# A change to a kernel

A Trainium2 kernel in raw Bass. Each change is traced through the code before it is run; then its result is given, and at the end why.

## The inputs

From the reference program:

~~~python
D_MODEL = 1024
BATCH = 1
SEQ = 512
DEPTH = 2
N_A = (DEPTH + 1) // 2
N_B = DEPTH - N_A
GLA_HEADS = 4
QK_DIM = D_MODEL // 2
V_DIM = D_MODEL
DK = QK_DIM // GLA_HEADS
DV = V_DIM // GLA_HEADS
GATE_RANK = 16
GATE_NORMALIZER = 16.0
CHUNK = 64
A_IN_DIM = 2 * QK_DIM + V_DIM + GATE_RANK + V_DIM
SB_HEADS = 16
SB_HEAD_DIM = D_MODEL // SB_HEADS
SB_DIM = SB_HEADS * SB_HEAD_DIM
Q_BLOCK = 128
N_GROUPS = 4
EXPERTS_PER_GROUP = 4
N_EXPERTS = N_GROUPS * EXPERTS_PER_GROUP
TOP_K = 2
D_EXPERT = D_MODEL // 2
RMS_EPS = 1e-6
kernel_name = "yoco_gla_stickbreaking_hmoe"
_drawn_inputs = setup_inputs
def setup_inputs(seed: int = 0) -> dict:
    key = jax.random.key(seed)
    ks = iter(jax.random.split(key, 32))
    f32 = jnp.float32
    def nrm(shape, scale):
        return jax.random.normal(next(ks), shape, f32) * scale
    def gain(shape):
        return 1.0 + 0.01 * jax.random.normal(next(ks), shape, f32)
    D = D_MODEL
    return {
        "x": jax.random.normal(next(ks), (BATCH, SEQ, D), f32),
        "a_norm": gain((N_A, D)),
        "a_w_in": nrm((N_A, D, A_IN_DIM), D ** -0.5),
        "a_w_gk2": nrm((N_A, GATE_RANK, QK_DIM), GATE_RANK ** -0.5),
        "a_b_gk2": nrm((N_A, QK_DIM), 0.01),
        "a_o_norm": gain((N_A, DV)),
        "a_w_out": nrm((N_A, V_DIM, D), V_DIM ** -0.5),
        "kv_norm": gain((D,)),
        "w_kv": nrm((D, 2 * SB_DIM), D ** -0.5),
        "b_norm": gain((N_B, D)),
        "b_w_q": nrm((N_B, D, SB_DIM), D ** -0.5),
        "b_w_out": nrm((N_B, SB_DIM, D), SB_DIM ** -0.5),
        "m_norm": gain((DEPTH, D)),
        "m_w_group": nrm((DEPTH, D, N_GROUPS), D ** -0.5),
        "m_b_group": nrm((DEPTH, N_GROUPS), 0.01),
        "m_w_expert": nrm((DEPTH, D, N_EXPERTS), D ** -0.5),
        "m_b_expert": nrm((DEPTH, N_EXPERTS), 0.01),
        "m_w_gate": nrm((DEPTH, N_EXPERTS, D, D_EXPERT), D ** -0.5),
        "m_w_up": nrm((DEPTH, N_EXPERTS, D, D_EXPERT), D ** -0.5),
        "m_w_down": nrm((DEPTH, N_EXPERTS, D_EXPERT, D), D_EXPERT ** -0.5),
        "final_norm": gain((D,)),
    }
def setup_inputs(seed=0):
    import zlib
    import numpy as np
    out = dict(_drawn_inputs(seed))
    spreads = {}
    factors = {'a_b_gk2': 3.748,
     'kv_norm': 4.57,
     'b_norm': 7.94,
     'm_b_group': 2.79,
     'm_b_expert': 3.998,
     'final_norm': 5.898}
    for name, (base, spread) in spreads.items():
        noise = np.random.default_rng([zlib.crc32(name.encode()), seed]).standard_normal(out[name].shape)
        drawn = base * np.exp(spread * noise) if base else spread * noise
        out[name] = __import__('jax').numpy.asarray(drawn.astype(out[name].dtype))
    for name, factor in factors.items():
        out[name] = (out[name] * factor).astype(out[name].dtype)
    return out
~~~

## The kernel

This version passes the check below. Parts that the changes do not touch are left out, as marked.

~~~python
from contextlib import ExitStack
import concourse.bass as bass
import numpy as np
from concourse import mybir
F32 = mybir.dt.float32
F32R = mybir.dt.float32r
BF16 = mybir.dt.bfloat16
I32 = mybir.dt.int32
U32 = mybir.dt.uint32
ALU = mybir.AluOpType
ACT = mybir.ActivationFunctionType
AX = mybir.AxisListType
P = 128
D = 1024
T = 512
NT = T // P
KT = D // P
EPS = 1e-6
LAYERS = 2
GH, DK, DV, RANK, CHUNK = 4, 128, 256, 16, 64
# ... lines 21 to 24 left out
NCH = T // CHUNK
# ... lines 26 to 30 left out
ZC = 5 * T // 2
# ... lines 32 to 45 left out
BK = 4
BN = 512
BW = BK * BN
RAW, PAIR_SLOTS = 4, 6
SPLIT = 2
A_BLOCKS = 16
E_BLOCKS = 6
L_BLOCKS = A_BLOCKS + NE * E_BLOCKS
# ... lines 54 to 58 left out
        for ins in instructions:
# ... lines 60 to 62 left out
def trunk(nc, x, a_norm, a_w_in, a_w_gk2, a_b_gk2, a_o_norm, a_w_out, kv_norm, w_kv, b_norm, b_w_q,
          b_w_out, m_norm, m_w_group, m_b_group, m_w_expert, m_b_expert, m_w_gate, m_w_up, m_w_down,
          final_norm, out):
    with ExitStack() as ctx:
# ... lines 67 to 70 left out
        rows = nc.dram_tensor("normed_rows", [T, D], F32).ap()
        row_quarters = rows.rearrange("t (q c) -> (t q) c", q=4)
        table = nc.dram_tensor("output_table", [ROWS, D], F32).ap()
        h = sb("h", [P, NT, D])
        with nc.sbuf_tensor("xn_r", [P, NT * D], F32R) as xn_r:
            pass
        xn = sb("xn", [P, NT, D])
        with nc.sbuf_tensor("xT_f", [P, 4, BW], F32) as xT_f:
            pass
        xT_hi = sb("xT_hi", [P, KT, T], F32R)
        xT_lo = sb("xT_lo", [P, KT, T], F32R)
        raw = sb("raw", [P, RAW, BW])
        with nc.sbuf_tensor("w_f", [P, 4, BW], F32) as w_f:
# ... lines 84 to 86 left out
        with nc.sbuf_tensor("s_f", [P, 2 * ZC], F32) as s_f:
# ... lines 88 to 91 left out
        gain = sb("gain", [P, D])
        with nc.sbuf_tensor("pad_r", [P, 14336 + DV], F32R) as pad_r:
            pass
        with nc.sbuf_tensor("pad_b", [P, 2 * (14336 + DV)], BF16) as pad_b:
            pass
        pad = sb("pad", [P, 14336 + DV])
# ... lines 98 to 101 left out
        before = sb("before", [P, P], BF16)
# ... lines 103 to 113 left out
        rstd = sb("rstd", [P, 16])
        decay = sb("decay", [P, GH, NCH])
# ... lines 116 to 125 left out
        raw_slots = [raw[:, s, :] for s in range(RAW)]
        hi_slots, lo_slots = ([w[:, s, :] for s in range(SPLIT)] for w in (w_hi, w_lo))
        pair_slots = [t[:, 2 * n:2 * n + 2, :] for t in (raw, w_f, xT_f) for n in range(2)]
        pair_slots.append(xn[:, :, :].rearrange("p (b i) n -> p b (i n)", b=2))
        for layer in range(LAYERS):
# ... lines 131 to 135 left out
        gate = region(6144, 2048).rearrange("p (h t) -> p h t", h=GH)
        lrT = pad[0:RANK, 4096:4096 + T]
        wgk2 = pad[0:RANK, 4096 + T:4096 + 2 * T]
        v = region(8192, 4096).rearrange("p (i n) -> p i n", i=NT)
# ... lines 140 to 146 stand in the diff
        rawf = raw[:, 0:2, :].rearrange("p s n -> p (s n)")
        wt = rawf[:, 0:5 * T]
        zt = [rawf[:, 5 * T:7 * T], rawf[:, 7 * T:8 * T], gain[:, :]]
        zt_first = xn[:, 0, :]
# ... lines 151 to 153 left out
        xg = pad[0:CAP, 3072:3072 + D]
        sil2, hid2, y2 = region(4096, 3 * P), region(4608, 3 * P), region(5120, 6 * P)
        xe = [s_f[:, ZC * n:ZC * n + KT * CAP].rearrange("p (k c) -> p k c", k=KT) for n in range(2)]
        he = [s_f[:, n:n + BK * CAP].rearrange("p (k c) -> p k c", k=BK) for n in (ZC + KT * CAP, KT * CAP)]
        sil = pad[0:CAP, 4096:4096 + F]
        hid = pad[0:CAP, 4608:4608 + F]
        y_sb = pad[0:CAP, 8192:8192 + D]
# ... lines 161 to 163 left out
        y_rows = [xn[:, i, :] for i in range(NT)] + [region(D * i, D) for i in range(NT)]
# ... lines 165 to 200 left out
        hT = [region(9216 + D * n, D) for n in range(2)]
# ... lines 202 to 208 left out
        ps = ctx.enter_context(nc.psum_tensor("ps", [P, 8, 512], F32))
# ... lines 210 to 215 left out
        A = sems("gains_loaded small_loaded hi_done act_chain ssq_done rs_first xT_hi_done panel_out lr_hi_done first_hi bc_out "
                 "gate_ln gate_exp ktok_out half_squared o_squared xn_scaled router_exp z_exp z_ln "
                 "weights_done oT_hi_done hT_out router_loaded rows_stored")
        V = sems("lo_done first_lo dve_chain gains_out qk_out lr_ready ms_ready diag_ready xn_ready xT_lo_done h_half gates_in "
                 "gate_abs gate_cum q_dec k_inv gate_toend k_toend att_out state_done og_ready r_ready hT_half "
                 "group_diff second_diff sel_ready places_ready tokens_ready quads_ready pos_ready last_list combined rstd_ready z_abs L_done L_lo_done oT_lo_done")
        M = sems("gains_tr bc_done blk_used xT_tr lr_done gates_done ktok_tr att_done upd_done inter_done out_half hT_tr logits_done "
# ... lines 223 to 238 left out
        ve, se, te, ge = nc.vector, nc.scalar, nc.tensor, nc.gpsimd
# ... lines 240 to 254 left out
        def pair_of(layer, p, g=0):
# ... lines 256 to 262 left out
        def used_before_split(c):
# ... lines 264 to 266 left out
            same = [L_BLOCKS * l + m for l in range(layer + 1) for m in range(A_BLOCKS) if L_BLOCKS * l + m < c]
# ... lines 268 to 275 left out
        streams = [[panel(a_w_in[0], c, k0) for c in a_cols for k0 in halves]
                   + [panel(a_w_out[0], c, k0) for c in (0, BN) for k0 in halves],
                   [panel(w_kv, c, k0) for c in (D, D + BN, 0, BN) for k0 in halves]
                   + [panel(b_w_q[0], c, k0) for c in (0, BN) for k0 in halves]
                   + [panel(b_w_out[0], c, k0) for c in (0, BN) for k0 in halves]]
        def expert_block(layer, kind, e, half):
            w = {"g": m_w_gate, "u": m_w_up, "d": m_w_down}[kind][layer]
            w = w[bass.ds(e, 1), :, :].rearrange("o k n -> (o k) n")
            if kind == "d":
                return w.rearrange("(p h b) n -> p h (b n)", h=2, b=2)[:, half:half + 1, :]
            return w.rearrange("(p h b) n -> p h (b n)", h=2, b=BK)[:, half:half + 1, :]
        def blocks_of(layer):
            return layer * L_BLOCKS + A_BLOCKS
        LOOPS = (NE - 4) // STEPS
        DENSE_LOADS = A_BLOCKS // RAW * 16
        LAST = 4 + E_BLOCKS * (NE - 2)
        Y_STORES = 6
        def out_banks(j, half):
            return ps[:, 4 + 2 * (j % 2) + half, :]
        def h_halves(layer, j, half):
            return 2 * NT * layer + 2 * j + half + 1
        def by_group(t):
            return t.rearrange("p (g c) -> p g c", g=GROUPS)
        def out_halves(layer, j, half):
            at = 2 * half + j if layer == 0 and j < 2 else 2 * j + half
            return 2 * (NT - 1) * layer + at + 1
        def panel_banks(p):
            return slice(4 * (p % 2), 4 * (p % 2) + 4)
# ... lines 304 to 306 left out
        def block_of(part, r, i):
            first = {0: T * r, 1: T * r, 2: 2 * P * r, 3: T * r + 3 * P}[i]
            return slice(first, first + ZW[i])
# ... lines 310 to 317 left out
        def o_of(i):
            return psf[:, 2048 + 1024 * (i % 2):3072 + 1024 * (i % 2)]
# ... lines 320 to 322 left out
        def last_banks(layer, i):
            first = D * i if layer else D * min(i, 1)
            return psf[:, first:first + D]
        XT = [0, NT, None, 2 * NT]
        def tile_banks(turn, i):
            first = D * (i % 2) + (0 if turn == 1 else 2048)
            return psf[:, first:first + D]
# ... lines 330 to 345 left out
        def _(sp):
            def load(src, c):
                layer, n = divmod(c, L_BLOCKS)
                if n >= RAW:
                    sp.wait_ge(V["lo_done"], splits(c - RAW))
                elif layer:
                    sp.wait_ge(M["blk_used"], L_BLOCKS - 10 + 2 * (n // 2 + 1))
                sp.dma_start(raw_slots[raw_slot(c)].rearrange("p (k n) -> p k n", n=src.shape[2]), src).then_inc(raw_of(c)[0], 16)
            def load_pair(layer, p, blocks, g=0):
                B = blocks_of(layer)
                if p == OWN:
                    sp.wait_ge(A["rows_stored"], 16 * NT * (layer + 1))
                elif p > OWN:
                    sp.wait_ge(M["blk_used"], number(B + 2 * (p - PAIR_SLOTS - (p == OWN + 1)) + 2, g))
                elif p < 2:
                    sp.wait_ge(V["lo_done"], splits(B - 3 + 2 * p))
                else:
                    sp.wait_ge(M["blk_used"], B - 2 if p < 4 else B)
                for n, src in enumerate(blocks):
                    sp.dma_start(pair_slots[slot_of(p)][:, n, :].rearrange("p (k n) -> p k n", n=src.shape[2]),
                                 src).then_inc(pair_of(layer, p)[0], 16)
            def load_up(layer, p, e, half, g=0):
                load_pair(layer, p, [expert_block(layer, kind, e, half) for kind in "gu"], g)
            def load_down(layer, p, e, g=0):
                load_pair(layer, p, [expert_block(layer, "d", e, half) for half in (0, 1)], g)
            for i in range(NT):
                sp.dma_start(h[:, i, :], x[0, i * P:(i + 1) * P, :]).then_inc(x_loaded[i], 16)
# ... lines 373 to 375 left out
            with nc.allow_non_contiguous_dma(reason="512 gate biases and 16 columns a row"):
                for dst, src in ((lr_raw[:, :, :], a_w_in[0, :, GK0:GK0 + RANK].rearrange("(k p) r -> p k r", p=P)),
                                 (wgk2, a_w_gk2[0]), (bgk[:, :], a_b_gk2[0].rearrange("(h p) -> p h", p=P)),
                                 (onorm, a_o_norm[0].partition_broadcast(P))):
                    sp.dma_start(dst, src).then_inc(A["small_loaded"], 16)
            for layer in range(LAYERS):
# ... lines 382 to 389 stand in the diff
                B = blocks_of(layer)
                if layer:
                    sp.wait_ge(M["av_done"], PAIRS)
                for half in (0, 1):
                    load_up(layer, half, 0, half)
                def step(e, k, g=0):
# ... lines 396 to 398 left out
                    if isinstance(e, int) and e == 1:
                        sp.wait_ge(E["x_loaded0"], x_loads(layer, 0, -1))
# ... lines 401 to 403 left out
                with sp.Fori(0, LOOPS) as g:
# ... lines 405 to 408 left out
            for i in range(NT):
                if i == 2:
                    sp.wait_ge(A["xn_scaled"], LAYERS + 1)
                else:
                    sp.wait_ge(V["xn_ready"], NT * LAYERS + (1, 3, None, 4)[i])
                sp.dma_start(out[0, i * P:(i + 1) * P, :], xn[:, i, :]).then_inc(out_stored, 16)
            sp.wait_ge(out_stored, 16 * NT)
        @block.scalar
        def _(act):
            def split(c):
                act.wait_ge(*raw_of(c))
                if used_before_split(c):
                    act.wait_ge(M["blk_used"], used_before_split(c))
                hi, raw_block = hi_slots[split_slot(c)], raw_slots[raw_slot(c)]
                if gain_of(c) is None:
                    se.copy(hi, raw_block).then_inc(A["hi_done"], 1)
                    return
                for kk in range(BK):
                    n, cols = KT * gain_of(c) + BK * (c % 2) + kk, slice(BN * kk, BN * (kk + 1))
                    ins = se.activation(hi[:, cols], raw_block[:, cols], ACT.Copy, scale=gainT[:, n:n + 1])
                    if c == 0 and kk < BK - 1:
                        ins.then_inc(A["first_hi"], 1)
                ins.then_inc(A["hi_done"], 1)
            def load_small(pairs, done):
                with nc.allow_non_contiguous_dma(reason="512 gate biases and 20 router columns a row"):
                    for dst, src in pairs:
                        act.dma_start(dst, src).then_inc(done, 16)
# ... lines 436 to 451 left out
            def out_tiles(layer):
                def squares(j, first, last, n):
                    act.wait_ge(V["h_half"], h_halves(layer, j, last // BN - 1))
                    se.activation(xn[:, j, first:last], h[:, j, first:last], ACT.Square,
                                  accum_out=ss[:, n:n + 1]).then_inc(A["half_squared"], 1)
                def hT_out(j, width):
# ... lines 458 to 460 left out
                    se.copy(hT[j % 2][:, 0:width], psf[:, 0:width]).then_inc(A["hT_out"], 1)
                def rows_out(j):
                    act.dma_start(rows[j * P:(j + 1) * P, :], xn[:, j, :]).then_inc(A["rows_stored"], 16)
                for j in range(NT - 1):
                    squares(j, 0, D, j)
                    rsqrt_first(j, j + 1)
                    hT_out(j, D)
# ... lines 468 to 472 left out
                squares(j, BN, D, j + 1)
# ... lines 474 to 476 left out
                se.activation(xn[:, j, :], xn[:, j, :], ACT.Copy, scale=rstd[:, j:NT]).then_inc(A["xn_scaled"], 1)
# ... lines 478 to 483 left out
            def squares_of(event, i):
                wait_h(act, event, i)
                junk = {0: xn[:, i, :], 2: y_rows[2 * i], 4: region(4096 + D * i, D)}[event]
                se.activation(junk, h[:, i, :], ACT.Square, accum_out=ss[:, i:i + 1]).then_inc(A["ssq_done"], 1)
# ... lines 488 to 491 left out
            def tile_hi(turn, i):
                act.wait_ge(M["xT_tr"], XT[turn] + i + 1)
                se.copy(tile_of(xT_hi, i), tile_banks(turn, i).rearrange("p (k t) -> p k t", k=KT)).then_inc(A["xT_hi_done"], 1)
# ... lines 495 to 497 left out
            def panel_out_tokens(p, last_block, dst, func=ACT.Copy):
                act.wait_ge(M["blk_used"], last_block + 1)
                for i in range(NT):
                    ins = se.activation(dst[:, i, :], ps[:, 4 * (p % 2) + i, :], func, scale=rstd[:, i:i + 1])
# ... lines 502 to 508 left out
            act.wait_ge(V["lr_ready"], 1)
            se.copy(lr_hi, lr_raw[:, :, :]).then_inc(A["lr_hi_done"], 1)
# ... lines 511 to 529 left out
            act.wait_ge(V["gate_toend"], 1)
            se.activation(gate, gate, ACT.Exp, scale=1.0 / GATE_NORM).then_inc(A["gate_exp"], 1)
            for n in range(6, 10):
                split(n)
# ... lines 534 to 540 stand in the diff
            se.preload_act_table_set(LN_EXP)
            act.wait_ge(M["ktok_tr"], 1)
            se.copy(gate[:, 0:2, :], ps[:, 0:2, :]).then_inc(A["ktok_out"], 1)
            split(13)
            def o_squares(i):
# ... lines 546 to 557 stand in the diff
            o_squares(0)
            o_squares(1)
            o_first(0)
            o_squares(2)
            o_first(1)
            tile_hi(1, 0)
            o_squares(3)
# ... lines 565 to 574 stand in the diff
                    se.copy(xg_hi[:, 4 * f:4 * f + 4, :],
                            ps[:, 4 + f, 0:4 * CAP].rearrange("p (k c) -> p k c", k=4)).then_inc(S["x_hi"], 1)
            def silu(S, i, reuse=True):
                if reuse:
                    act.wait_ge(S["mul"], i)
                se.activation(sil, ps[0:CAP, 0, :], ACT.Silu).then_inc(S["silu"], 1)
            def h_hi(S, i, out):
                act.wait_ge(S["h_tr"], i + 1)
                se.copy(out, ps[:, 6, 0:BK * CAP].rearrange("p (k c) -> p k c", k=BK)).then_inc(S["h_hi"], 1)
            def silu_of_parts(i, used, g=0, reuse=True):
                act.wait_ge(M["blk_used"], number(used, g))
# ... lines 586 to 589 left out
            def y_out_of_parts(i, used, g=0, stored=None):
                act.wait_ge(M["blk_used"], number(used, g))
                if stored is not None:
                    act.wait_ge(E["y_stored"], 16 * Y_STORES * stored)
                se.copy(y2, psf[:, 1024:1024 + D - 2 * P]).then_inc(E["y_out"], 1)
            def y_out(S, i):
                se.copy(y_sb, psf[0:CAP, 1024:2048]).then_inc(S["y_out"], 1)
            def experts(layer):
# ... lines 598 to 610 left out
                def tile(j):
# ... lines 612 to 614 left out
                    for b, (kind, half) in enumerate((k, f) for k in "gud" for f in (0, 1)):
                        if b:
                            act.wait_ge(W["lo"], 6 * j + b)
                        src = expert_block(layer, kind, e, half)
                        act.dma_start(over_raw.rearrange("p (k n) -> p k n", n=src.shape[2]),
                                      src).then_inc(W["loaded"], 16)
# ... lines 621 to 623 left out
                        se.copy(hi_slots[b % SPLIT], over_raw).then_inc(W["hi"], 1)
# ... lines 625 to 633 left out
                act.wait_ge(M["blk_used"], B + NE * E_BLOCKS)
# ... lines 635 to 665 left out
            def oT_hi(q):
                act.wait_ge(M["av_done"], q + 1)
                se.copy(xT_hi[:, q, :], ps[:, 7, :]).then_inc(A["oT_hi_done"], 1)
# ... lines 669 to 697 left out
            se.activation(xn[:, 2, :], xn[:, 2, :], ACT.Copy, scale=rstd[:, 2:3]).then_inc(A["xn_scaled"], 1)
        @block.vector
        def _(dve):
            link = Chain(dve, V["dve_chain"])
            def split(c):
                if c:
                    dve.wait_ge(A["hi_done"], splits(c))
                lo, hi, raw_block = lo_slots[split_slot(c)], hi_slots[split_slot(c)], raw_slots[raw_slot(c)]
                if gain_of(c) is None:
                    ve.tensor_tensor(lo, raw_block, hi, ALU.subtract).then_inc(V["lo_done"], 1)
                    return
                for kk in range(BK):
                    n, cols = KT * gain_of(c) + BK * (c % 2) + kk, slice(BN * kk, BN * (kk + 1))
                    if c == 0:
                        dve.wait_ge(*((A["first_hi"], kk + 1) if kk < BK - 1 else (A["hi_done"], 1)))
                    ins = ve.scalar_tensor_tensor(lo[:, cols], raw_block[:, cols], gainT[:, n:n + 1], hi[:, cols],
                                                  ALU.mult, ALU.subtract)
                    if c == 0 and kk < BK - 1:
                        ins.then_inc(V["first_lo"], 1)
                ins.then_inc(V["lo_done"], 1)
            norms = [0]
            def refine(first, last, final=0):
                norms[0] += 1
                dve.wait_ge(A["rs_first"], norms[0])
                a, b, m, o = (t[:, first:last] for t in (y0, y1, ms, rstd))
# ... lines 723 to 730 left out
            def mean_square(event, first, last):
                dve.wait_ge(A["ssq_done"], NT * (event // 2) + last)
                ve.tensor_scalar(ms[:, first:last], ss[:, first:last], 1.0 / D, EPS, ALU.mult, ALU.add).then_inc(V["ms_ready"], 1)
# ... lines 734 to 736 left out
            def diagonals():
                for i in range(NT):
                    ve.tensor_scalar(diag[:, i, :], ident[:, :], rstd[:, i:i + 1], None, ALU.mult).then_inc(V["diag_ready"], 1)
            def normed(use, tiles=range(NT)):
                dve.wait_ge(G["gain_loaded"], 16 * (use + 1))
                for i in tiles:
                    ve.scalar_tensor_tensor(xn[:, i, :], h[:, i, :], rstd[:, i:i + 1], gain[:, :],
                                            ALU.mult, ALU.mult).then_inc(V["xn_ready"], 1)
            def tile_lo(turn, i):
                dve.wait_ge(A["xT_hi_done"], XT[turn] + i + 1)
                ve.tensor_tensor(tile_of(xT_lo, i), tile_banks(turn, i).rearrange("p (k t) -> p k t", k=KT), tile_of(xT_hi, i),
                                 ALU.subtract).then_inc(V["xT_lo_done"], 1)
            def panel_out_features(p, last_block, dst, scale=1.0):
                dve.wait_ge(M["blk_used"], last_block + 1)
# ... lines 751 to 759 left out
            def out_tiles(layer):
                B, squared = blocks_of(layer), (NT + 1) * layer
                ve.memset(beats, 0.0)
                def add(j, half):
                    if j < NT - 1:
                        dve.wait_ge(M["out_half"], out_halves(layer, j, half))
                    else:
                        dve.wait_ge(M["blk_used"], B - 2 + 2 * half)
                    d = h[:, j, half * BN:(half + 1) * BN]
                    ve.tensor_tensor(d, d, out_banks(j, half), ALU.add).then_inc(V["h_half"], 1)
                def logits_in(j):
                    dve.wait_ge(M["logits_done"], NT * layer + j + 1)
                    return ve.scalar_tensor_tensor(lg[:, j, :], ps[:, 2 + j % 2, NR * j:NR * (j + 1)], rstd[:, j:j + 1],
                                                   r_bias[:, layer, :], ALU.mult, ALU.add)
                def times_gain(half):
                    cols = slice(half * BN, (half + 1) * BN)
                    return ve.tensor_tensor(xn[:, j, cols], h[:, j, cols], gain[:, cols], ALU.mult)
                for j in range(NT - 1):
# ... lines 778 to 780 left out
                    ve.tensor_scalar(ms[:, j:j + 1], ss[:, j:j + 1], 1.0 / D, EPS, ALU.mult, ALU.add).then_inc(V["ms_ready"], 1)
# ... lines 782 to 788 left out
                link(ve.tensor_scalar(ms[:, NT:NT + 1], ss[:, j:NT], 1.0 / D, EPS, ALU.mult, ALU.add))
# ... lines 790 to 793 left out
                ve.tensor_copy(hT[j % 2][:, BN:D], ps[:, 1, :]).then_inc(V["hT_half"], 1)
                dve.wait_ge(A["half_squared"], squared + NT + 1)
                ve.scalar_tensor_tensor(ms[:, j:NT], ss[:, NT:NT + 1], 1.0 / D, ms[:, NT:NT + 1],
# ... lines 797 to 808 left out
            ve.tensor_tensor(lr_raw[:, :, :], lr_raw[:, :, :], gainT[:, 0:KT].unsqueeze(2).broadcast_to([P, KT, RANK]),
                             ALU.mult).then_inc(V["lr_ready"], 1)
            dve.wait_ge(A["lr_hi_done"], 1)
            ve.tensor_tensor(lr_lo, lr_raw[:, :, :], lr_hi, ALU.subtract).then_inc(V["lr_ready"], 1)
# ... lines 813 to 819 left out
            ve.tensor_tensor(lrT, ps[0:RANK, 7, :], rstd_row[0:RANK, :], ALU.mult).then_inc(V["lr_ready"], 1)
            split(3)
            dve.wait_ge(M["gates_done"], 1)
# ... lines 823 to 831 left out
            panel_out_features(2, 3, qT, DK ** -0.5)
# ... lines 833 to 840 left out
            ve.tensor_tensor(gate_c, cum_c[:, :, CHUNK - 1:CHUNK].broadcast_to([P, GH * NCH, CHUNK]), cum_c,
# ... lines 842 to 862 left out
            def state_of(c):
                dve.wait_ge(M["upd_done"], c + 1)
                if c >= 4:
                    dve.wait_ge(M["inter_done"], c - 3)
# ... lines 867 to 875 left out
            def o_mean(i):
                dve.wait_ge(A["o_squared"], GH * (i + 1))
                heads = slice(GH * i, GH * (i + 1))
                ve.tensor_scalar(ms[:, heads], ss[:, heads], 1.0 / DV, EPS, ALU.mult, ALU.add).then_inc(V["ms_ready"], 1)
            def gated(i):
# ... lines 881 to 890 stand in the diff
            split(13)
            o_mean(0)
            state_of(4)
            state_of(5)
# ... lines 895 to 898 left out
            o_mean(2)
            tile_lo(1, 0)
            gated(2)
            o_mean(3)
# ... lines 903 to 912 stand in the diff
                    ve.tensor_tensor(xg_lo[:, 4 * f:4 * f + 4, :],
                                     ps[:, 4 + f, 0:4 * CAP].rearrange("p (k c) -> p k c", k=4),
                                     xg_hi[:, 4 * f:4 * f + 4, :], ALU.subtract).then_inc(S["x_lo"], 1)
            def mul(S, i, reuse=True):
# ... lines 917 to 1136 left out
            def oT_lo(q):
                dve.wait_ge(A["oT_hi_done"], q + 1)
                ve.tensor_tensor(xT_lo[:, q, :], ps[:, 7, :], xT_hi[:, q, :], ALU.subtract).then_inc(V["oT_lo_done"], 1)
# ... lines 1140 to 1149 left out
            dve.wait_ge(V["lo_done"], splits(B + 13))
# ... lines 1151 to 1168 left out
            def final_rows(i, factor=True):
                if factor:
                    normed(2, [i])
                else:
                    ve.tensor_tensor(xn[:, i, :], h[:, i, :], gain[:, :], ALU.mult).then_inc(V["xn_ready"], 1)
# ... lines 1174 to 1187 left out
        def _(pe):
            def three(o, a_hi, a_lo, b_hi, b_lo, start, stop):
                te.matmul(o, a_hi, b_hi, start=start, stop=False)
                te.matmul(o, a_hi, b_lo, start=False, stop=False)
                return te.matmul(o, a_lo, b_hi, start=False, stop=stop)
            def transposed_tile(turn, event, i):
# ... lines 1194 to 1196 left out
                for k in range(KT):
                    ins = te.transpose(tile_banks(turn, i)[:, P * k:P * (k + 1)], h[:, i, P * k:P * (k + 1)], ident[:, :])
                ins.then_inc(M["xT_tr"], 1)
            def rstd_row_sums(event):
                pe.wait_ge(V["diag_ready"], NT * (event // 2 + 1))
                for i in range(NT):
                    ins = te.matmul(ps[:, 6, P * i:P * (i + 1)], neg_one[:, :].bitcast(F32), diag[:, i, :],
                                    start=i == 0, stop=True, skip_group_check=True)
                ins.then_inc(M["bc_done"], 1)
            def dense_first(p, c, turn, event, first, between, between_half, behind=lambda i: None):
                def half(j, n):
                    by_quarters = c + n + j == 0
                    if not by_quarters:
                        pe.wait_ge(V["lo_done"], splits(c + n))
                    pe.wait_ge(V["xT_lo_done"], XT[turn] + j + 1)
                    if event == 2 and j >= 2:
                        pe.wait_ge(V["combined"], added(0, NT - 1, 2))
                    for kk in range(BK):
                        k, s = BK * n + kk, split_slot(c + n)
                        if by_quarters:
                            pe.wait_ge(*((V["first_lo"], kk + 1) if kk < BK - 1 else (V["lo_done"], 1)))
                        part, wide = slice(P * j, P * (j + 1)), slice(BN * kk, BN * (kk + 1))
                        ins = three(ps[:, 4 * (p % 2) + j, :], xT_hi[:, k, part], xT_lo[:, k, part],
                                    hi_slots[s][:, wide], lo_slots[s][:, wide], start=k == 0, stop=k == KT - 1)
                    if j == NT - 1:
                        ins.then_inc(M["blk_used"], 1)
                transposed_tile(turn, event, 0)
                first()
                for j in range(NT):
# ... lines 1226 to 1228 left out
                    half(j, 0)
                    if j < NT - 1:
                        transposed_tile(turn, event, j + 1)
                        behind(j + 1)
# ... lines 1233 to 1239 stand in the diff
                    pe.wait_ge(V["lo_done"], splits(c + n))
                    for kk in range(BK):
                        k = BK * n + kk
                        for j in range(4):
                            part = slice(P * j, P * (j + 1))
                            wide = slice(BN * kk, BN * (kk + 1))
                            cols = slice(BN * kk + P * j, BN * kk + P * (j + 1))
                            o = ps[:, 4 * (p % 2) + j, :]
                            s = split_slot(c + n)
                            if feature_major:
                                ops = hi_slots[s][:, cols], lo_slots[s][:, cols], xT_hi[:, k, :], xT_lo[:, k, :]
# ... lines 1251 to 1257 stand in the diff
            pe.wait_ge(G["consts"], 1)
            def gate_input(k):
                if k == 0:
                    pe.wait_ge(V["lr_ready"], 2)
                ins = three(ps[0:RANK, 7, :], lr_hi[:, k, :], lr_lo[:, k, :], xT_hi[:, k, :], xT_lo[:, k, :],
# ... lines 1263 to 1265 left out
            def low_rank():
                for k in range(KT):
                    gate_input(k)
            def token_factors():
# ... lines 1270 to 1281 stand in the diff
            dense(4, 6, False)
            pe.wait_ge(V["qk_out"], 2)
            dense(5, 8, False)
            pe.wait_ge(A["panel_out"], 2)
            dense(6, 10, False)
            pe.wait_ge(V["k_inv"], 1)
            pe.wait_ge(A["panel_out"], 3)
            for i in range(NT):
                for j in range(GH):
                    t = slice(P * i, P * (i + 1))
                    ins = te.matmul(ps[:, 4 + i, P * j:P * (j + 1)], kinv[:, j, t], qT[:, j, t], start=True, stop=True)
# ... lines 1293 to 1295 left out
            for i in range(NT):
                for j in range(GH):
                    ins = te.transpose(ps[:, i, P * j:P * (j + 1)], kT[:, j, P * i:P * (i + 1)], ident[:, :])
# ... lines 1299 to 1302 left out
            def rows_of(c):
                return slice(CHUNK * (c % 2), CHUNK * (c % 2 + 1))
            def updates(i):
                chunks = [c for c in (2 * i, 2 * i + 1) if c < NCH - 1]
# ... lines 1307 to 1311 left out
                for j in range(GH):
                    for c in chunks:
                        a = 1024 * (c % 2) + DV * j
                        ins = te.matmul(psf[:, a:a + DV], ktok[rows_of(c), i, DK * j:DK * (j + 1)],
                                        v[rows_of(c), i, DV * j:DV * (j + 1)], start=True, stop=True)
                        if j == GH - 1:
                            ins.then_inc(M["upd_done"], 1)
            def within(i):
# ... lines 1320 to 1322 left out
                if i >= 2:
                    pe.wait_ge(A["o_squared"], GH * (i - 1))
                for j in range(GH):
                    te.matmul(o_of(i)[:, DV * j:DV * (j + 1)], att[:, i, P * j:P * (j + 1)],
                              v[:, i, DV * j:DV * (j + 1)], start=j % 2 == 0, stop=True, skip_group_check=True)
            def between_chunks(i):
                chunks = [c for c in (2 * i, 2 * i + 1) if c]
                pe.wait_ge(V["state_done"], GH * chunks[-1])
                for j in range(GH):
                    for c in chunks:
                        ins = te.matmul(o_of(i)[rows_of(c), DV * j:DV * (j + 1)],
                                        qT[:, j, CHUNK * c:CHUNK * (c + 1)], states[c % 4][:, j, :],
                                        start=False, stop=True, skip_group_check=True)
                        if j == GH - 1:
                            ins.then_inc(M["inter_done"], 1)
            def og_transposed(i):
                pe.wait_ge(V["og_ready"], i + 1)
                if i >= 2:
                    pe.wait_ge(V["xT_lo_done"], XT[1] + i - 1)
                for k in range(KT):
                    ins = te.transpose(tile_banks(1, i)[:, P * k:P * (k + 1)], xn[:, i, P * k:P * (k + 1)], ident[:, :])
# ... lines 1344 to 1348 left out
                between_chunks(i - 1)
                within(i)
            between_chunks(NT - 1)
            def out_proj(layer):
                c = L_BLOCKS * layer + 12
                def half(j, n, between=lambda: None):
                    if j >= 2:
                        pe.wait_ge(V["h_half"], h_halves(layer, j - 2, n))
                    for b in (0, 1):
                        block = c + 2 * n + b
                        if j == 0:
                            pe.wait_ge(V["lo_done"], splits(block))
                            if n == 0 and layer:
                                pe.wait_ge(V["oT_lo_done"], PAIRS)
                        if layer == 0 and n + b == 0:
                            pe.wait_ge(V["xT_lo_done"], XT[1] + j + 1)
                        for kk in range(BK):
                            k, slot = BK * b + kk, split_slot(block)
                            part, wide = slice(P * j, P * (j + 1)), slice(BN * kk, BN * (kk + 1))
                            ins = three(out_banks(j, n), xT_hi[:, k, part], xT_lo[:, k, part],
                                        hi_slots[slot][:, wide], lo_slots[slot][:, wide], start=k == 0, stop=k == KT - 1)
                        if j == NT - 1:
                            ins.then_inc(M["blk_used"], 1)
                        if b == 0:
                            between()
                    if j < NT - 1:
                        ins.then_inc(M["out_half"], 1)
                def h_transposed_to(j, ks):
                    pe.wait_ge(V["h_half"], h_halves(layer, j, ks[-1] // BK))
                    if j:
                        pe.wait_ge(A["hT_out"], NT * layer + j)
                    for k in ks:
                        ins = te.transpose(psf[:, P * k:P * (k + 1)], h[:, j, P * k:P * (k + 1)], ident[:, :])
                    ins.then_inc(M["hT_tr"], 1)
                def logits(j, ks):
                    for k in ks:
# ... lines 1385 to 1389 left out
                        ins = te.matmul(ps[:, 2 + j % 2, NR * j:NR * (j + 1)], hT[j % 2][:, P * k:P * (k + 1)], r_w[:, k, :],
# ... lines 1391 to 1396 left out
                    h_transposed_to(last, range(BK))
                if layer == 0:
                    og_transposed(0)
                    og_transposed(1)
# ... lines 1401 to 1409 stand in the diff
                    logits(0, range(KT))
                    h_transposed_to(1, range(KT))
                    half(2, 1)
                    logits(1, range(KT))
                    half(last, 0)
                    h_transposed_to(2, range(KT))
                else:
                    for j in range(NT):
                        half(j, 0)
                        if j:
                            h_transposed_to(j - 1, range(KT))
                        if j < last:
                            half(j, 1)
                            if j:
                                logits(j - 1, range(KT))
                half(last, 1, two_tiles)
# ... lines 1426 to 1428 left out
            def every(n, k):
                return slice(k, k + n * (P - 1) + 1, n)
            def x_transposed(S, i, loads):
                pe.wait_ge(S["x_loaded0"], loads)
                for f in (0, 1):
                    for k in range(4):
                        ins = te.transpose(ps[:, 4 + f, CAP * k:CAP * (k + 1)],
                                           xg[:, every(KT, 4 * f + k)], ident[0:CAP, 0:CAP])
                    ins.then_inc(S["x_tr"], 1)
            def up_block(which, half, slot, used):
                for kk in range(BK):
                    k = BK * half + kk
                    wide = slice(BN * kk, BN * (kk + 1))
                    ins = three(ps[0:CAP, which, :], xg_hi[:, k, :], xg_lo[:, k, :], hi_slots[slot][:, wide],
                                lo_slots[slot][:, wide], start=k == 0, stop=k == KT - 1)
                ins.then_inc(used, 1)
            def down_block(half, slot, used, a_hi, a_lo):
                for kk in range(2):
                    k = 2 * half + kk
                    for n in range(2):
                        wide = slice(D * kk + BN * n, D * kk + BN * (n + 1))
                        ins = three(ps[0:CAP, 2 + n, :], a_hi[:, k, :], a_lo[:, k, :], hi_slots[slot][:, wide],
                                    lo_slots[slot][:, wide], start=k == 0, stop=k == BK - 1)
                ins.then_inc(used, 1)
            def h_transposed(S, i):
                pe.wait_ge(S["mul"], i + 1)
                for k in range(BK):
                    ins = te.transpose(ps[:, 6, CAP * k:CAP * (k + 1)], hid[:, every(BK, k)], ident[0:CAP, 0:CAP])
                ins.then_inc(S["h_tr"], 1)
            def lists(n_lists, bank, width):
                pe.wait_ge(V["places_ready"], n_lists)
                for n in range(2 * NT):
                    ins = te.matmul(ps[0:CAP, bank, 0:2 * width], row_b[:, n, :], ids_b[:, n, :, 0:width],
                                    start=n == 0, stop=n == 2 * NT - 1)
                ins.then_inc(M["lists_done"], 1)
            def experts(layer):
                B, I = blocks_of(layer), NE * layer
                def column_tiles(kind, bank, ks, last_k, stationary, weights, width):
                    parts = (2, 4)[kind]
                    rows = P // parts
                    for k in ks:
                        for n in range(parts):
                            ins = te.matmul(ps[rows * n:rows * (n + 1), bank + kind, 0:width // parts],
# ... lines 1472 to 1474 left out
                def up(i, p, m, g=0, reuse=True):
# ... lines 1476 to 1478 left out
                    for kind in (0, 1):
                        for n in (0, 1):
# ... lines 1481 to 1489 left out
                            if kind == 1:
                                ins.then_inc(M["blk_used"], 2)
                def down(i, p, m, g=0):
# ... lines 1493 to 1499 left out
                    def w_block(k, parts, part):
                        first = D * (k % 2) + D // parts * part
                        return w[:, k // 2, first:first + D // parts]
                    for kind in (1, 0):
                        ins = column_tiles(kind, 2, range(BK), BK - 1, h_block, w_block, D)
                    ins.then_inc(M["blk_used"], 2)
                def down_by_token(i, p):
# ... lines 1507 to 1515 left out
                    ins.then_inc(M["blk_used"], 2)
# ... lines 1517 to 1699 left out
        def _(pool):
# ... lines 1701 to 1746 left out
            ge.tensor_tensor(sg3, sg3, onorm.unsqueeze(1).broadcast_to([P, NT * GH, DV]), ALU.mult).then_inc(G["sg_ready"], 1)
            def experts(layer):
# ... lines 1749 to 1774 left out
                for i in range(1, NE):
# ... lines 1776 to 1778 left out
                    for n in range(2):
                        pool.dma_start(table[bass.ds((i - 1) * CAP, HALF), D // 2 * n:D // 2 * (n + 1)],
                                       y2[HALF * n:HALF * (n + 1), 0:D // 2]).then_inc(E["y_stored"], 16)
                    for n in range(4):
                        pool.dma_start(table[bass.ds((i - 1) * CAP + HALF, REST), D // 4 * n:D // 4 * (n + 1)],
                                       y2[REST * n:REST * (n + 1), D // 2:D - 2 * P]).then_inc(E["y_stored"], 16)
# ... lines 1785 to 1840 left out
~~~

## The check

Each version is built for the chip and then run in the instruction-level simulator with its race detector on. The run must end, and the outputs must be finite and agree with the reference within bounds. A version can fail by a data race, a semaphore race, a deadlock, NaN or inf, wrong values, a read of memory that it has not written, or a refusal by the build. The simulator fills memory that was never written with NaN and refuses most reads of bytes that still belong to an earlier tile.

## Change 1, to the kernel above

~~~diff
--- before.py
+++ after.py
@@ -140,7 +140,9 @@
         states = [region(n, 1024).rearrange("p (h e) -> p h e", h=GH) for n in (12288, 13312, 2048, 3072)]
         reset = region(12288, T)
         onorm = region(14336, DV)
-        sg = raw[:, 2:4, :].rearrange("p s n -> p (s n)").rearrange("p (i n) -> p i n", i=NT)
+        sg = xn[:, :, :]
+        o_copies = [s_f[:, D * n:D * (n + 1)] for n in range(2)]
+        squares_junk = [s_f[:, 2 * D + DV * n:2 * D + DV * (n + 1)] for n in range(2)]
         cum = xn[:, 0:2, :].rearrange("p a (b t) -> p (a b) t", b=2)
         kT1 = region(0, 4096).rearrange("p (q t) -> p q t", q=KT)
         qT1 = region(4096, 4096).rearrange("p (q t) -> p q t", q=KT)
@@ -382,8 +384,6 @@
                 for n, src in enumerate(streams[layer]):
                     if layer == 0 and n < 2:
                         continue
-                    if layer == 0 and n == A_BLOCKS - 2:
-                        sp.wait_ge(V["og_ready"], NT)
                     if layer and n == RAW:
                         sp.wait_ge(E["x_loaded3"], outputs_loaded(0, 3))
                     load(src, layer * L_BLOCKS + n)
@@ -534,7 +534,6 @@
             panel_out_tokens(4, 7, v[:, :, BN:2 * BN])
             split(10)
             split(11)
-            act.wait_ge(V["lo_done"], 12)
             panel_out_tokens(5, 9, sg[:, :, 0:BN], ACT.Silu)
             split(12)
             panel_out_tokens(6, 11, sg[:, :, BN:2 * BN], ACT.Silu)
@@ -546,12 +545,13 @@
                 act.wait_ge(M["inter_done"], 2 * i + 1)
                 o = o_of(i)
                 if i < NT - 1:
-                    se.copy(xn[:, i, :], o)
-                if i >= 2:
-                    act.wait_ge(A["o_squared"], GH * (i - 1))
+                    if i >= 2:
+                        act.wait_ge(V["og_ready"], i - 1)
+                    se.copy(o_copies[i % 2], o)
                 for j in range(GH):
-                    junk = 1024 * (i % 2) + DV * j
-                    se.activation(s_f[:, junk:junk + DV], o[:, DV * j:DV * (j + 1)], ACT.Square,
+                    if GH * i + j >= 2:
+                        act.wait_ge(A["o_squared"], GH * i + j - 1)
+                    se.activation(squares_junk[j % 2], o[:, DV * j:DV * (j + 1)], ACT.Square,
                                   accum_out=ss[:, GH * i + j:GH * i + j + 1]).then_inc(A["o_squared"], 1)
             def o_first(i):
                 rsqrt_first(GH * i, GH * (i + 1))
@@ -565,10 +565,11 @@
             o_first(2)
             tile_hi(1, 1)
             o_first(3)
+            act.wait_ge(M["inter_done"], NCH - 1)
+            split(14)
             tile_hi(1, 2)
+            split(15)
             tile_hi(1, 3)
-            split(14)
-            split(15)
             def x_hi(S, i):
                 for f in (0, 1):
                     act.wait_ge(S["x_tr"], 2 * i + (f + 1))
@@ -881,10 +882,10 @@
                 refine(GH * i, GH * (i + 1))
                 dve.wait_ge(G["sg_ready"], 1)
                 for j in range(GH):
-                    o = xn[:, i, DV * j:DV * (j + 1)]
-                    src = o if i < NT - 1 else o_of(i)[:, DV * j:DV * (j + 1)]
-                    ins = ve.scalar_tensor_tensor(o, src, rstd[:, GH * i + j:GH * i + j + 1],
-                                                  sg[:, i, DV * j:DV * (j + 1)], ALU.mult, ALU.mult)
+                    cols = slice(DV * j, DV * (j + 1))
+                    src = o_copies[i % 2][:, cols] if i < NT - 1 else o_of(i)[:, cols]
+                    ins = ve.scalar_tensor_tensor(xn[:, i, cols], src, rstd[:, GH * i + j:GH * i + j + 1],
+                                                  sg[:, i, cols], ALU.mult, ALU.mult)
                 ins.then_inc(V["og_ready"], 1)
             for c in range(4):
                 state_of(c)
@@ -903,10 +904,10 @@
             tile_lo(1, 1)
             gated(3)
             tile_lo(1, 2)
+            split(14)
             tile_lo(1, 3)
+            split(15)
             router_weights(0)
-            split(14)
-            split(15)
             def x_lo(S, i):
                 for f in (0, 1):
                     dve.wait_ge(S["x_hi"], 2 * i + (f + 1))
@@ -1233,7 +1234,7 @@
                     else:
                         between_half()
                     half(j, 1)
-            def dense(p, c, feature_major, middle=lambda: None):
+            def dense(p, c, feature_major, middle=lambda: None, behind_k=lambda k: None):
                 for n in (0, 1):
                     if n:
                         middle()
@@ -1251,7 +1252,9 @@
                             else:
                                 ops = xT_hi[:, k, part], xT_lo[:, k, part], hi_slots[s][:, wide], lo_slots[s][:, wide]
                             ins = three(o, *ops, start=k == 0, stop=k == KT - 1)
-                    ins.then_inc(M["blk_used"], 1)
+                        if kk == BK - 1:
+                            ins.then_inc(M["blk_used"], 1)
+                        behind_k(k)
             def gains_transposed():
                 pe.wait_ge(A["gains_loaded"], 16 * 5)
                 te.transpose(ps[:, 7, 0:5 * KT], gain_rows, ident[0:5 * KT, 0:5 * KT]).then_inc(M["gains_tr"], 1)
@@ -1270,12 +1273,15 @@
                 pe.wait_ge(G["consts"], 2)
                 rstd_row_sums(0)
             dense_first(0, 0, 0, 0, gains_transposed, low_rank, token_factors)
-            pe.wait_ge(V["lr_ready"], 3)
-            for i in range(GH):
-                ins = te.matmul(ps[:, 4 + i, :], wgk2[:, DK * i:DK * (i + 1)], lrT, start=True, stop=True)
-            ins.then_inc(M["gates_done"], 1)
+            def gate_rows(i):
+                if i == 0:
+                    pe.wait_ge(V["lr_ready"], 3)
+                if i < GH:
+                    ins = te.matmul(ps[:, 4 + i, :], wgk2[:, DK * i:DK * (i + 1)], lrT, start=True, stop=True)
+                    if i == GH - 1:
+                        ins.then_inc(M["gates_done"], 1)
             pe.wait_ge(A["panel_out"], 1)
-            dense(2, 2, True)
+            dense(2, 2, True, behind_k=gate_rows)
             pe.wait_ge(V["gates_in"], GH)
             dense(3, 4, True)
             pe.wait_ge(V["qk_out"], 1)
@@ -1401,9 +1407,10 @@
                     pe.wait_ge(A["o_squared"], GH * (NT - 1))
                     half(0, 0)
                     og_transposed(2)
+                    half(1, 0)
                     og_transposed(3)
-                    for j, n in ((1, 0), (0, 1), (1, 1)):
-                        half(j, n)
+                    half(0, 1)
+                    half(1, 1)
                     pe.wait_ge(V["xT_lo_done"], XT[1] + NT)
                     h_transposed_to(0, range(KT))
                     half(2, 0)
~~~

### Trace

1. The hunks in order.
 - `sg` moves from raw slots 2 and 3 to `xn[:, :, :]`; `o_copies` and `squares_junk` are new views of `s_f`.
 - The SP queue drops its `og_ready` wait before block 14.
 - ACT drops `lo_done` 12 before panel 5.
 - `o_squares` copies tiles into `o_copies` and rotates two junk buffers under waits on `o_squared`.
 - ACT moves splits 14 and 15 between the tile copies, behind `inter_done` 7.
 - `gated` reads `o_copies` and writes `xn` over `sg`.
 - DVE moves splits 14 and 15 among the `tile_lo` calls.
 - `dense` gains `behind_k` and moves its `blk_used` increment.
 - The four gate matmuls become `gate_rows`, run inside `dense(2, 2, True)`.
 - `out_proj` of layer 0 issues `half(1, 0)` before `og_transposed(3)`.

2. Space and extents of the new views. `s_f` is 2 * ZC = 2 * 1280 = 2560 words. `o_copies` cover 0 to 2048 and `squares_junk` 2048 to 2560, so the views end exactly at the edge. The old junk stayed below 2048; any other holder of 2048 to 2560 in this phase would be on a left-out line.

3. Does `sg` in `xn` overwrite a live `cum` (`xn[:, 0:2, :]`)? Panel 5 is the first `sg` write. Earlier in ACT order stands `act.wait_ge(V["gate_toend"], 1)`, raised by the DVE subtraction that reads `cum_c`. Work ahead of it in the strict FIFO of DVE is finished by then. The lines around that subtraction are partly left out, so only the printed reader can be closed, and it closes.

4. Are raw slots 2 and 3 safe without the two removed waits? `load` for block 14 still waits `V["lo_done"]` for block 10, the last user of slot 2, and block 15 likewise waits for block 11. With `sg` gone nothing printed puts other data there before blocks 14 and 15 are loaded, so the removal is consistent.

5. `o_squares` by hand.
 - i = 0 and i = 1 copy to slots 0 and 1 with no `og_ready` wait. i = 2 reuses slot 0 after `og_ready` >= 1, which is `gated(0)` complete. i = 3 makes no copy.
 - For n = GH*i + j, the wait is `o_squared` >= n - 1, so squares 0 to n - 2 are complete; the junk slot n % 2 was last used by n - 2. At n = 2 the wait is 1, at n = 15 it is 14. These are sound.
 - Could ACT block for ever on `og_ready` 1? `gated(0)` needs `o_first(0)`, which is issued before `o_squares(2)`, so no cycle appears in the printed lines.

6. `gated` writes `xn[:, i, cols]` and reads the same elements as `sg`, elementwise and after `sg_ready`. For tiles 0 to 2 the source is `o_copies`. For tile 3 the source is still PSUM: `o_of(i)[:, cols] if` not `i < NT - 1`. `o_of(3)` is psf 3072 to 4096, which is banks 6 and 7; heads 0 and 1 lie in bank 6. That read has to be protected until `gated(3)` ends.

7. `dense(2, 2, True)` with `gate_rows`: panel 2 uses banks 0 to 3 and the gate rows banks 4 to 7. The calls at k = 0 to 3 issue one row each, and the first waits `lr_ready` 3, raised by the DVE read of bank 7. DVE raises it before `split(3)`, while the first half needs only split 2, so there is no cycle. At kk = 3, `blk_used` is raised once per half, as before; `gates_done` follows on row 3. This closes.

8. Splits 14 and 15: ACT runs `split(14)`, `tile_hi(1, 2)`, `split(15)`, `tile_hi(1, 3)`; DVE runs `tile_lo(1, 2)`, `split(14)`, `tile_lo(1, 3)`, `split(15)`. `tile_lo(1, 2)` needs only the high copy of tile 2, and ACT has already issued split 14 without needing DVE's split 14. No crossing is found. The slot placement is on left-out lines.

9. `out_proj`, layer 0. Counts first: `out_halves` gives 1, 2, 3, 4 for (0,0), (1,0), (0,1), (1,1), and the new issue order keeps that sequence.
 - Banks: `out_banks(j, half)` is 4 + 2 * (j % 2) + half, so `half(0, 0)` writes bank 4 and `half(1, 0)` bank 6.
 - Bank 4 belonged to `o_of(2)`. Its readers are `o_squares(2)` alone, since `gated(2)` takes the copy, and `pe.wait_ge(A["o_squared"], GH * (NT - 1))` covers it at 12.
 - Bank 6 belongs to `o_of(3)`. What orders `half(1, 0)` after its readers?

10. Waits ahead of `half(1, 0)` in the new order.
 - Its own: j = 1, so no `h_half` wait and no `lo_done` wait; at n + b = 0 it waits `xT_lo_done` >= XT[1] + 2, which is `tile_lo(1, 1)`.
 - From `og_transposed(2)`: `og_ready` >= 3 and `xT_lo_done` >= XT[1] + 1.
 - On DVE the order is `tile_lo(1, 1)`, then `gated(3)`. So XT[1] + 2 arrives before `gated(3)` has even begun.
 - ACT's reads of the bank are covered: `o_squares(3)` precedes `tile_hi(1, 1)`, on which `tile_lo(1, 1)` depends. DVE's reads are not.
 - The old order ran `og_transposed(3)` first, whose `pe.wait_ge(V["og_ready"], 4)` held bank 6 until `gated(3)` finished. Now that wait comes after the matmuls.

11. Could some other link save it? `og_ready` reaches 4 only on the last multiply of `gated(3)`, and no earlier PE instruction in `out_proj` waits for 4. `lo_done` for blocks 12 and 13 comes from splits before `o_mean(0)`. Nothing orders the PE write against the DVE read. The `start=True` matmul at k = 0 may replace o for heads 0 and 1 while DVE reads it. The Trainium skill's PSUM page states that a TensorE write and a VectorE access to one bank and quadrant at the same time raise a collision, with no arbitration.

12. Weighing. The missing order in steps 9 to 11 exists on every schedule, because `tile_lo(1, 1)` releases PE just as DVE turns to `gated(3)`. Damaged values would only follow from that conflict, and no deadlock or refusal was found earlier. The forecast is a data race on PSUM bank 6 between the matmuls of `half(1, 0)` and the reads of `o_of(3)` in `gated(3)`.

Verdict before the run: it fails with a data race (chance of passing: 4 in 100).

### Result

The version failed with a data race.

~~~text
PsumBankConflict: PSUM bank conflict (core 0): DVE READ(ps) and the earlier PE WRITE(ps) both use PSUM bank 6, partitions 0-31, and nothing orders them: the earlier instruction is PE instruction #802 and engine DVE is only synchronized with PE instructions through #761.
Prior Instruction I-3839 :  PE Matmult out=[dt.float32@ps_set+3072:[[4096, 128], [1, 512]]] in=[dt.float32r@w_hi_set+3072:[[4096, 128], [1, 512]], dt.float32r@xT_lo_set+1152:[[4096, 128], [1, 128]]] start_tensor_calc=False stop_tensor_calc=False tile_size=(128, 128) tile_position=(0, 0) 
Current Instruction I-1771 : DVE TensorScalarPtr wait:S[sg_ready]>=1 out=[dt.float32@xn_set+3072:[[4096, 128], [1, 256]]] in=[dt.float32@ps_set+3072:[[4096, 128], [1, 256]], dt.float32@rstd_set+12:[[16, 128], [1, 1]], dt.float32@xn_set+3072:[[4096, 128], [1, 256]]] op0=AluOpType.mult reverse0=False op1=AluOpType.mult reverse1=False apply_transpose=False is_tensor_scalar_addr=False is_scalar_tensor_tensor=True is_tensor_tensor_scan=False negate_second_output=False 
~~~

## Trying a fix

Steps 9 to 11 found this: PE #802 is `half(1, 0)` writing bank 6 (`ps_set+3072`), and the DVE read is `gated(3)`, head 0. A repair must delay that write until `og_ready` reaches `NT`; a wait before it keeps the new issue order.

~~~diff
--- before.py
+++ after.py
@@ -1408,4 +1408,5 @@
                     half(0, 0)
                     og_transposed(2)
+                    pe.wait_ge(V["og_ready"], NT)
                     half(1, 0)
                     og_transposed(3)
~~~

`og_ready` reaches 4 on the last multiply of `gated(3)`, after both heads in bank 6 are read. `gated(3)` needs `o_first(3)` and `tile_lo(1, 1)`, which rest on transposes 0 and 1, issued earlier, so the wait closes no cycle. No count or space changes. The remaining risk is a later fault the conflict hid, most likely in the moved splits 14 and 15, whose slots are on left-out lines. Chance of passing: 87 in 100.

The patched version passed the check.

The run confirms that the race on bank 6 is gone and that no other fault shows; the version was not run on a chip. The wait cures the fault but orders more than it needs: `og_ready` 4 also waits for heads 2 and 3, which lie in bank 7. The try's sentence that a repair must wait until `og_ready` reaches `NT` is therefore too strict: an increment on the multiply of head 1, waited for by PE, would put the write after both reads of bank 6 (not run). With the wait as tried, `half(1, 0)` again starts only after the whole of `gated(3)`, as in the old order. `half(1, 1)` in bank 7 already stands behind `og_transposed(3)`.

## Why change 1 failed

The deciding rule is that two engines must not meet in one PSUM bank and quadrant, so a wait must cover each reader of the bank before PE writes it again. It comes from the message and from the Trainium skill's PSUM page. That page reports an error status and wrong data where the two accesses overlap. Without an overlap the order is still needed: a write that lands before the read leaves `gated(3)` the sums of `half(1, 0)` in place of heads 0 and 1 of `o_of(3)`. Neither outcome was run on a chip.

Before the change, `og_transposed(3)` stood ahead of `half(1, 0)`, and its `og_ready` wait held the write back.

The trace in hindsight. The forecast was right, and steps 9 to 11 decided it.

Steps 2, 3, 4 and 8 rested partly on left-out lines: other users of `s_f` and `xn`, `raw_slot` and the split slots. The patched version leaves those parts of the change as they are, so its pass closes them for this check, though not for a chip.

To carry over. When an instruction is moved ahead of another on its queue, list the waits that the other one carried. Then check, for each earlier access by another engine to the memory that the moved instruction writes (in PSUM, to its bank and quadrant), that the remaining waits still put it first, directly or through a chain.
